# A change to a kernel

A Trainium2 kernel in raw Bass. Each change is traced through the code before it is run; then its result is given, and at the end why.

## The inputs

From the reference program:

~~~python
D_MODEL = 1024
BATCH = 1
SEQ = 1024
DEPTH = 1
HEAD_DIM = 64
SWA_HEADS = 8
SWA_KV_HEADS = 2
SWA_WINDOW = 128
DSA_HEADS = 8
DSA_KV_RANK = 128
IDX_HEADS = 8
IDX_DIM = 64
IDX_TOPK_MAX = 256
DSA_QBLOCK = 128
REL_BUCKETS = 32
REL_MAX_DIST = 128
N_SELF_HEADS = SWA_HEADS + DSA_HEADS
MEM_LEN = 256
MEM_HEADS = 4
MEM_HEAD_DIM = D_MODEL // MEM_HEADS
D_FF = 4 * D_MODEL
DN_ALPHA = (2.0 * DEPTH) ** 0.25
DN_BETA = (8.0 * DEPTH) ** -0.25
LN_EPS = 1e-5
NEG_INF = -1e30
IN_SPLITS = (SWA_HEADS * HEAD_DIM,
             SWA_KV_HEADS * HEAD_DIM,
             SWA_KV_HEADS * HEAD_DIM,
             DSA_HEADS * HEAD_DIM,
             DSA_KV_RANK,
             IDX_HEADS * IDX_DIM,
             IDX_DIM,
             IDX_HEADS)
D_IN = sum(IN_SPLITS)
MIX_WIDTH = (SWA_HEADS + DSA_HEADS) * HEAD_DIM
GRID_W = 64
CTX_LEN = 256
N_MIXERS = 2
M_HEADS = 4
M_DV = D_MODEL // M_HEADS
M_DK = M_DV // 2
M_CHUNK = 128
F_GROUPS = 8
F_GROUP_DIM = D_MODEL // F_GROUPS
def setup_inputs(seed=0):
    out = dict(first_inputs(seed))
    for name, value in second_inputs(seed + 1).items():
        if name != "x":
            out[name + "_2"] = value
    return out
def setup_inputs(seed=0):
    import zlib
    import numpy as np
    out = dict(_drawn_inputs(seed))
    spreads = {}
    factors = {'b_in': 4.199,
     'swa_sinks': 22.079,
     'dsa_kv_norm_g': 6.282,
     'idx_k_ln_g': 5.163,
     'idx_k_ln_b': 8.0,
     'b_o': 2.748,
     'xa_bq': 52.223,
     'xa_bkv': 4.273,
     'xa_bo': 2.711,
     'b_up': 3.939,
     'b_down': 2.961,
     'ffn_conv_b_2': 7.803}
    for name, (base, spread) in spreads.items():
        noise = np.random.default_rng([zlib.crc32(name.encode()), seed]).standard_normal(out[name].shape)
        drawn = base * np.exp(spread * noise) if base else spread * noise
        out[name] = __import__('jax').numpy.asarray(drawn.astype(out[name].dtype))
    for name, factor in factors.items():
        out[name] = (out[name] * factor).astype(out[name].dtype)
    return out
~~~

## The kernel

This version passes the check below. Parts that the changes do not touch are left out, as marked.

~~~python
from contextlib import ExitStack
import numpy as np
import concourse.bass as bass
from concourse import mybir
F32 = mybir.dt.float32
F32R = mybir.dt.float32r
BF16 = mybir.dt.bfloat16
I32 = mybir.dt.int32
ALU = mybir.AluOpType
ACT = mybir.ActivationFunctionType
AX = mybir.AxisListType
P = 128
D = 1024
T = 1024
NT = T // P
KC = D // P
MEM = 256
# ... lines 18 to 29 left out
ALPHA = 2.0 ** 0.25
# ... lines 31 to 52 left out
FT = bases(("vb", 2), ("xt0a", 8), ("qa1", 3), ("xt0b", 8), ("qa2", 5), ("iq", 8), ("ka", 2), ("ukT", 1),
           ("mif", 4), ("qb1", 4), ("qb0a", 2), ("ckT", 4), ("qb0b", 2), ("memT", 4), ("xk", 8), ("xt1", 16), ("xq", 16), ("xt2", 16),
# ... lines 55 to 64 left out
def picking(n):
    return 0 <= n < NT and ORDER[n] >= 2
ADA_SLOTS = sorted([(n, i) for n in (-1, 1) for i in (1, 3, 5, 7)] + [(n, i) for n in (0, 6) for i in range(NH)])
def pick_rounds(n, i):
    g = NH * n + i + NH
    if g < len(FIRST_ROUNDS):
        a = sum(FIRST_ROUNDS[:g])
        return FIRST, a, a + (FIRST_ROUNDS[g] + 1) // 2, a + FIRST_ROUNDS[g]
    m, r = (n + 2, 0) if i == NH - 1 else (n + 1, 4 * i + 4)
    return (m, r, r + 2, r + 4) if picking(m) else None
def shared_jobs(n, i):
# ... lines 76 to 88 left out
    if k > FIRST and picking(k):
# ... lines 90 to 117 left out
def build_program(nc, I, out):
    with ExitStack() as ctx:
# ... lines 120 to 131 left out
        XR, XR_r = sb_twice("x_rows", [P, NT, D])
        XT, XT_r = sb_twice("x_cols", [P, KC, T])
        WB, WB_r = zip(*[sb_twice(f"weights{i}", [P, KC, BW]) for i in range(2)])
        MSK = nc.alloc_sbuf_tensor_at("mask_rows", [P, 2, T], BF16, offset=nc.sbuf_base - 4 * KC * BW)
        Q, Q_r = sb_twice("wide", [P, 8, T])
        ROW = sb("rows", [P, 3, D])
# ... lines 138 to 151 left out
        def view(base, at, shape):
            n = int(np.prod(shape))
            v = base[:, at:at + n]
            if len(shape) == 1:
                return v
            if len(shape) == 2:
                return v.rearrange("p (a b) -> p a b", a=shape[0])
            return v.rearrange("p (a b c) -> p a b c", a=shape[0], b=shape[1])
        def over_last(v, n):
            return v.unsqueeze(2).to_broadcast([v.shape[0], v.shape[1], n])
        def over_mid(v, n):
            return v.unsqueeze(1).to_broadcast([v.shape[0], n, v.shape[1]])
        XTf = XT[:, :, :].rearrange("p a b -> p (a b)")
        XRf = XR[:, :, :].rearrange("p a b -> p (a b)")
        Qf = Q[:, :, :].rearrange("p a b -> p (a b)")
        ROWf = ROW[:, :, :].rearrange("p a b -> p (a b)")
        stf = st[:, :, :].rearrange("p a b -> p (a b)")
        iqT = view(R, 0, (4, T))
        kaT = view(R, 4096, (2, T))
        ikT = view(R, 6144, (T,))
        cT = view(R, 7168, (T,))
        cR = view(R, 8192, (NT, RANK))
        misc = view(R, 9216, (NT, MISC))
        SB = view(EX, 0, (NH, 2 * P))
        LG = view(R, 11840, (2, T))
        PT = view(R, 13888, (16, P))
        RL = view(EX, 2048, (2, T))
# ... lines 179 to 184 stand in the diff
        cnt, need, side, begun, edge, limit, over = [ROWf[:, 2848 + i:2849 + i] for i in range(7)]
        limit_i, over_i = limit.bitcast(I32), over.bitcast(I32)
        QL = view(XTf, 7168, (NH, P))
        WB1f = WB[1][:, :, :].rearrange("p a b -> p (a b)")
        WB0f = WB[0][:, :, :].rearrange("p a b -> p (a b)")
        PS_T = view(WB1f, T, (2, 4, P))
        modr = view(WB1f, 2 * T, (2, 3, ADA_Q))
        adaw = view(WB0f, 0, (2, KC, ADA_W))
        wuk = view(ROWf, 0, (NH, DH))
        wukT = view(ROWf, 512, (4, P))
        wuv = view(ROWf, 1024, (NH, DH))
        mrow = view(ROWf, 1536, (MISC,))
        kvg = view(ROWf, 1864, (RANK,))
        ikg = view(ROWf, 1992, (2, DH))
        far = view(ROWf, 2120, (NH,))
        sink = view(ROWf, 2128, (NH,))
        mx = view(ROWf, 2136, (NH,))
# ... lines 202 to 215 left out
        memT = view(R, 2048, (KC, MEM))
# ... lines 217 to 226 left out
        X_HI = XT_r
        X_LO1 = Q_r
        X_LO2 = [view(v, 0, (KC, BW)) for v in (EX_r[:, :], XR_r[:, :, :].rearrange("p a b -> p (a b)"))]
        H_HI = view(R_r, 0, (4, T))
        H_LO = view(R_r, 4096, (4, T))
        X_LO3 = view(R_r, 0, (KC, T))
        X_LO0 = [view(R_r, at + k * T, (T,)) for at, ks in ((0, 4), (8192, 4)) for k in range(ks)]
        Q_HI, Q_LO = X_HI, X_LO1
# ... lines 235 to 262 left out
        li, lf, bb, uu, tmp, enm, wsr = [view(Qf, i * T, (T,)) for i in range(7)]
        ones = view(Qf, 7 * T, (P,))
        krow = view(Qf, 7 * T + BW, (BW,))
        MM = ROW[:, 0, :]
        SEL = view(ROWf, T, (2 * MH, P))
        KS = view(ROWf, 2 * T, (2, BW))
# ... lines 269 to 272 left out
        qT = view(XRf, 4 * T, (MH, T))
        kT = view(XRf, 0, (MH, T))
# ... lines 275 to 291 left out
        XN = Q
# ... lines 293 to 295 left out
        UU = view(R, 8192, (2, T))
        GG = view(R, 10240, (2, T))
        TC = view(R, 12288, (2, T))
        cw = view(R, 14336, (4, 4))
        XS = view(R, 12288, (4, BW))
        S = {}
        def s(name):
            if name not in S:
                S[name] = sem(name)
            return S[name]
# ... lines 306 to 308 left out
        rows_in, cols_in, own_dve, own_act = s("rows_in"), s("cols_in"), s("own_dve"), s("own_act")
# ... lines 310 to 353 left out
        WO0 = len(blocks)
# ... lines 355 to 412 left out
        def loaded(b):
            return 16 * sum(len(p) for i, (p, _, _) in enumerate(blocks[:b + 1]) if i % 2 == b % 2)
# ... lines 415 to 418 left out
        def _(sp):
            for t in range(NT):
                sp.dma_start(XR[:, t, :], I["x"][0, t * P:t * P + P, :]).then_inc(s(f"x_in{t}"), 16)
                if t == 1:
                    for i, v in enumerate((I["ln_emb_g"], I["ln_emb_b"])):
                        sp.dma_start(ROW[:, i, :], v.partition_broadcast(P)).then_inc(rows_in, 16)
            def load(b):
                if b >= 2:
                    sp.wait_ge(blocks[b - 2][1], blocks[b - 2][2])
                if b in fine:
                    for piece in blocks[b][0]:
                        a, z, src = piece if b < WO0 else (0, cut(WRAW[b % 2], b).shape[2], piece)
# ... lines 431 to 439 left out
            for b in range(WO0):
# ... lines 441 to 449 left out
                job = ("ada", 3 * n + 2)
                sp.wait_ge(u_free[U_BANK[job]], U_AT[job] + 1)
                dst = mods_d[:, ADA_N * n:ADA_N * n + ADA_N].rearrange("r (a q c) -> r a q c", a=3, q=4)
                for q in range(4):
                    sp.dma_start(dst[:, :, q, :], modr[32 * q:32 * q + 2, n % 2, :, :]).then_inc(s(f"mods_out{n % 2}"), 16)
            sp.wait_ge(f_ready, FT["qb0b"] + 2)
            for n in range(NT):
                for j in range(ADA_N // ADA_W * n, ADA_N // ADA_W * (n + 1)):
                    if j >= 2:
                        sp.wait_ge(u_ready, UJ[("ada", j - 2)] + 1)
                    sp.dma_start(adaw[:, j % 2], cols_of(I["ada_w_2"][0], ADA_W * j, ADA_W * j + ADA_W)).then_inc(s(f"ada_in{j % 2}"), 16)
                if n > 0:
                    mods_out(n - 1)
            mods_out(NT - 1)
            load(WO0)
            for j in range(2):
                sp.wait_ge(s(f"mods_out{j}"), 64 * 4)
# ... lines 467 to 472 stand in the diff
            sp.dma_start(memR, I["mem"][0].rearrange("(t p) d -> p t d", p=P)).then_inc(s("mem_in"), 16)
            sp.dma_start(vrow, I["xa_bkv"][0, D:2 * D].partition_broadcast(P)).then_inc(s("mem_in"), 16)
            for b in range(WO0 + 2, XO0 + 2):
                load(b)
            sp.wait_ge(s("x_oe"), NT)
            sp.dma_start(ctxR, I["ctx_2"][0].rearrange("(t p) d -> p t d", p=P)).then_inc(s("ctx_in"), 16)
            sp.wait_ge(s("gw_zero"), 2)
            for gi in range(2):
                for d in range(2):
                    a = 3072 + 8 * d + 4 * gi
                    sp.dma_start(GW[:, :, 64 * gi + 32 * d:64 * gi + 32 * d + 4], cols_of(m_w, a, a + 4)).then_inc(s("gw_in"), 16)
                    sp.dma_start(gb[32 * d:32 * d + 4, gi:gi + 1], I["m_in_b_2"][0, a:a + 4].rearrange("(p c) -> p c", c=1)).then_inc(s("gw_in"), 16)
            load(XO0 + 2)
            load(XO0 + 3)
            with sp.Fori(0, N_UP) as g:
                for j in range(2):
                    sp.wait_ge(t_ready, g * 16 + (TT["down"] - 8 + 8 * j))
# ... lines 490 to 498 left out
            for t in range(NT):
                sp.wait_ge(s("ln_done"), 3 * NT + t + 1)
                sp.dma_start(x_d[:, D * t:D * t + D], XR[:, t, :]).then_inc(s(f"x_kept{t}"), 16)
# ... lines 502 to 504 left out
            for j in range(4):
# ... lines 506 to 508 left out
                sp.dma_start(OB[j % 2], I["m_in_b_2"][0, 2048 + DV * j:2304 + DV * j].partition_broadcast(P)).then_inc(s(f"wo_in{j % 2}"), 16)
# ... lines 510 to 520 left out
            for t in range(NT // 2):
                sp.wait_ge(s("x_new"), t + 1)
                sp.dma_start(x_d[:, D * t:D * t + D], XR[:, t, :]).then_inc(s("x_out2"), 16)
# ... lines 524 to 559 left out
            for t in range(NT):
                sp.wait_ge(s("x_new"), NT + t + 1)
                sp.dma_start(out[0, t * P:t * P + P, :], XR[:, t, :]).then_inc(s("out_done"), 16)
            sp.wait_ge(s("out_done"), 16 * NT)
        @block.tensor
        def _(pe):
# ... lines 566 to 609 left out
            every = slice(None)
# ... lines 611 to 613 left out
            def product_t(n0, b0, x_hi, x_lo, ready=None):
                for j in range(4):
                    w = split_weights(b0 + j)
                    for t in range(NT):
                        if j == 0 and ready:
                            ready(t)
                        product(bank_t(n0 + 8 * j + t)[:, 0:HALF], [(pair(x_hi, x_lo, every, k, slice(t * P, t * P + P)),
# ... lines 621 to 631 left out
            def turn_x0(h):
                pe.wait_ge(s("ln_done"), 4 * h + 4)
                for k in range(KC):
                    o = bank(x0_tile(KC * h + k))
                    for j in range(4):
                        m = pe.transpose(o[:, j * P:j * P + P], XR[:, 4 * h + j, k * P:k * P + P], ident[:, :])
                    m.then_inc(f_ready, 1)
            def column_tile(n, b, c, h):
                w = [cut(v[b % 2], b) for v in (WHI, WLO)]
                product(bank(n)[:, 0:BW], [(pair(*w, every, k, slice(c * P, c * P + P)), (XH0[h][:, k, :], XL0[h][:, k, :]))
# ... lines 642 to 666 left out
            for q, (k0, k1) in enumerate(MI_K):
                split_weights(MI0 + q)
                w = [cut(v[(MI0 + q) % 2], MI0 + q) for v in (WHI, WLO)]
                for t in range(NT):
                    n, at = mi_tile(t), slice(t % 4 * P, t % 4 * P + P)
# ... lines 672 to 695 left out
            pe.wait_ge(f_free, FT["memT"])
            b = ORDER[FIRST]
            for h in range(NH):
                hp = slice(DH * (h % 2), DH * (h % 2) + DH)
# ... lines 700 to 721 left out
            def window_logits(m, e):
                o, c0 = shared(("a_log", m, e)), ORDER[m]
                lo, q = max(c0 - 1, 0), slice(c0 * P, c0 * P + P)
                width, r = (c0 + 1 - lo) * P, e % 2
                hp = slice(DH * r, DH * r + DH)
                for c in (2 * (e // 2), 2 * (e // 2) + 1):
                    ins = pe.matmul(o[:, (c % 2) * 256 + 256 - width:(c % 2) * 256 + 256], lhsT=Q[hp, c, q],
# ... lines 729 to 747 left out
            def index_dots(k, h, c):
                o, hp, b = shared(("ix", k, h, c)), slice(DH * (h % 2), DH * (h % 2) + DH), ORDER[k]
# ... lines 750 to 759 left out
            def latent_query(n, r):
                o, q, hp = shared(("query", n, r)), slice(ORDER[n] * P, ORDER[n] * P + P), slice(DH * r, DH * r + DH)
                for j in range(4):
                    ins = pe.matmul(o[:, j * P:j * P + P], lhsT=wukT[hp, j, :], rhs=Q[hp, 4 + j, q], start=True, stop=True)
                ins.then_inc(u_ready, 1)
            def sparse_logits(g):
# ... lines 766 to 775 left out
                if picking(n):
                    pe.wait_ge(s("picked"), n - FIRST + 1)
                for a in range(0, L, BW):
                    z = min(L, a + BW)
                    o = PS[:, 2 * (g % 2) + a // BW, 0:z - a]
                    ins = pe.matmul(o, lhsT=QL[:, g % NH, :], rhs=cT[:, a:z], start=True, stop=not picking(n))
                    if picking(n):
# ... lines 783 to 829 left out
            product_t(TT["wo"], WO0, Q_HI, Q_LO, lambda t: pe.wait_ge(s("q_lo"), t + 1))
            pe.wait_ge(s("mem_in"), 32)
            for k in range(0, KC, 2):
                o = bank(FT["memT"] + k // 2)
# ... lines 834 to 838 left out
            for j in range(2):
                gemm_f("xk", FT["xk"] + 4 * j, weights(WO0 + 4 + j), range(4), x=memT, halves=1, width=MEM)
            for j in range(2):
                gemm_t(TT["xv"] + 2 * j, weights(WO0 + 6 + j), x=memT, tiles=2)
            transposes("xt1", XR, s("ln_done"), lambda h: NT + 4 * h + 4)
            pe.wait_ge(f_free, FT["xq"])
            for j in range(2):
                for j2 in (2 * j, 2 * j + 1):
                    w = split_weights(XQ0 + j2)
                    for f in range(2):
                        for h in range(2):
                            o = bank(FT["xq"] + 4 * j2 + 2 * f + h)
                            product(o, [(pair(*w, every, k, slice(f * P, f * P + P)),
# ... lines 852 to 855 left out
            def memory_logits(i, heads):
                for h in heads:
                    for kk in range(2):
                        m = pe.matmul(PS[:, 2 * (i % 2) + h // 2, (h % 2) * MEM:(h % 2) * MEM + MEM],
                                      lhsT=Q[:, 2 * h + kk, i * P:i * P + P], rhs=xkT[:, 2 * h + kk, :],
# ... lines 861 to 889 left out
            product_t(TT["xo"], XO0, Q_HI, Q_LO)
            transposes("xt2", XR, s("ln_done"), lambda h: 2 * NT + 4 * h + 4)
            pe.wait_ge(f_free, FT["up"])
            def up1(g):
                for j in range(2):
                    pe.wait_ge(s("w_lo"), g * 4 + (F1 + 1 + j))
                    for f in range(2):
                        for h in range(2):
                            n = FT["up"] + 4 * j + 2 * f + h
                            pe.wait_ge(f_free, g * 8 + (n - 3))
                            product(PS[:, n % 4, :], [(pair(*W_UP[j], every, k, slice(f * P, f * P + P)),
                                                       pair(X_HI, X_LO1, every, k, slice(h * BW, h * BW + BW))) for k in range(KC)]
                                    ).then_inc(f_ready, 1)
            def down1(g, j, t, n):
                pe.wait_ge(t_free, g * 16 + (n - 3))
                product(PS[:, 4 + n % 4, :], [(pair(H_HI, H_LO, every, k, slice(t * P, t * P + P)),
# ... lines 906 to 1019 left out
            transposes("xtm", XR, s("xr_norm"), lambda h: 4 * h + 4)
# ... lines 1021 to 1029 left out
            for n in range(8):
# ... lines 1031 to 1033 left out
                product(bank(FT["mq"] + n)[:, 0:BW],
                        [(pair(*w, every, k, slice(f * P, f * P + P)), (XM_HI[h][:, k, :], XM_LO[:, k, h * BW:h * BW + BW]))
# ... lines 1036 to 1076 left out
            transposes("yT", Q, s("o_y"), lambda h: 1)
# ... lines 1078 to 1085 left out
            def up2_tile(o, part, h, buf):
                return product(o, [(pair(*W_UP[buf], every, k, slice(part * P, part * P + P)),
# ... lines 1088 to 1112 left out
            def terms2(t, ks, c0, buf):
                return [(pair(H_HI, H_LO, every, hidden_slot(c0 + k), slice(t * P, t * P + P)),
# ... lines 1115 to 1150 left out
        def _(act):
# ... lines 1152 to 1157 left out
            def load_rows(*rows):
                for i, v in rows:
                    act.dma_start(ROW[:, i, :], v.partition_broadcast(P)).then_inc(rows_in, 16)
# ... lines 1161 to 1167 left out
            def split_block(b):
                split(b % 2, loaded(b), width_of(b))
# ... lines 1170 to 1177 left out
            def layer_norm(i, beside=None):
                for t in range(NT + 1):
                    if t < NT:
                        tile_root(i, t)
                    if t >= 1:
                        act.wait_ge(s("ln_half"), NT * i + t)
                        act.activation(XR[:, t - 1, :], XR[:, t - 1, :], ACT.Copy, scale=rs[:, t - 1:t]).then_inc(s("ln_scaled"), 1)
                    if beside:
                        beside(t)
# ... lines 1187 to 1189 left out
            def empty(n, out_ap, bias=0.0, scale=1.0, width=BW, rows=P, func=ACT.Identity):
                act.wait_ge(f_ready, n + 1)
                act.activation(out_ap, PS[0:rows, n % 4, 0:width], func, bias=bias, scale=scale).then_inc(f_free, 1)
            def empty_xt(name, scale=None, bias=None):
                for h in range(2):
                    for k in range(KC):
                        o = XT[:, k, BW * h:BW * h + BW]
                        if scale is None:
                            empty(FT[name] + 8 * h + k, o)
                        else:
                            empty(FT[name] + 8 * h + k, o, bias=bias(k), scale=scale(k))
            for g in range(2):
                empty(FT["vb"] + g, vb[0:NH, g, :], width=N_BIAS, rows=NH)
# ... lines 1203 to 1206 left out
            def first_columns(t):
                if t in (3, 5):
                    split_block((t - 3) // 2)
                for i in {6: range(3), 7: range(3, 6), 8: range(6, 8)}.get(t, ()):
                    x0_high(i)
            layer_norm(0, first_columns)
            act.wait_ge(cols_in, 16)
            def column_out(n, name, dst, f, h):
                empty(n, dst[:, f, BW * h:BW * h + BW], bias=cols[:, COLS[name][0] + f:COLS[name][0] + f + 1])
            for f in range(3):
                column_out(FT["qa1"] + f, "qa", Q[:, 0:4, :], f, 0)
# ... lines 1218 to 1223 left out
            act.dma_start(mrow[:, 0:P], I["b_in"][0, 640:768].partition_broadcast(P)).then_inc(s("misc_in"), 16)
            act.dma_start(mrow[:, P:2 * P], I["b_in"][0, 1280:1408].partition_broadcast(P)).then_inc(s("misc_in"), 16)
            act.dma_start(mrow[:, 2 * P:MISC], I["b_in"][0, 1920:1992].partition_broadcast(P)).then_inc(s("misc_in"), 16)
            act.dma_start(kvg, I["dsa_kv_norm_g"][0].partition_broadcast(P)).then_inc(s("misc_in"), 16)
            act.dma_start(ikg[:, 0, :], I["idx_k_ln_g"][0].partition_broadcast(P)).then_inc(s("misc_in"), 16)
            act.dma_start(ikg[:, 1, :], I["idx_k_ln_b"][0].partition_broadcast(P)).then_inc(s("misc_in"), 16)
            act.dma_start(wuk, I["dsa_w_uk"][0].rearrange("h c d -> c h d")).then_inc(s("wuk_in"), 16)
            act.dma_start(wuv, I["dsa_w_uv"][0].rearrange("h c d -> c h d")).then_inc(attn_in, 16)
            act.dma_start(sink, I["swa_sinks"][0].partition_broadcast(P)).then_inc(attn_in, 16)
            for i, (f, h) in enumerate(QA_LAST):
                column_out(FT["qa2"] + i, "qa", Q[:, 0:4, :], f, h)
                if i == 3:
                    split_block(2)
            for f in range(4):
                for h in range(2):
                    column_out(FT["iq"] + 2 * f + h, "iq", iqT, f, h)
                    if (f, h) in ((0, 1), (2, 1)):
                        split_block(3 + f // 2)
            for h in range(2):
                a, z = BW * h, BW * h + BW
                empty(FT["ka"] + h, kaS[:, h, :], bias=cols[:, COLS["ka"][0]:COLS["ka"][1]])
# ... lines 1245 to 1248 left out
                if h == 0:
                    split_block(MI0)
            empty(FT["ukT"], wukT.rearrange("p a b -> p (a b)"))
            split_block(MI0 + 1)
            split_block(MI0 + 2)
# ... lines 1254 to 1256 left out
            split_block(QB0 + 1)
            root(1, 16)
            act.wait_ge(f_ready, FT["qb1"] + 4)
            for f in range(4):
                column_out(FT["qb1"] + f, "qb", Q[:, 4:8, :], f, 1)
# ... lines 1262 to 1269 left out
            for f in range(2):
                column_out(FT["qb0a"] + f, "qb", Q[:, 4:8, :], f, 0)
            for i, dst in ((0, cT), (2, ikT)):
                for h in range(2):
                    empty(FT["ckT"] + i + h, dst[:, BW * h:BW * h + BW])
            for f in range(2):
                column_out(FT["qb0b"] + f, "qb", Q[:, 4:8, :], 2 + f, 0)
# ... lines 1277 to 1283 left out
            def empty_shared(job):
# ... lines 1285 to 1293 left out
                elif kind == "a_out":
                    m, b = ORDER[job[1]], job[2]
                    ins = act.activation(Q[:, b, m * P:m * P + P], o[:, 0:P], ACT.Copy)
# ... lines 1297 to 1299 left out
                elif kind == "d_out":
                    n = ORDER[job[1]]
                    ins = act.activation(Q[:, 4:8, n * P:n * P + P], o.rearrange("p (a b) -> p a b", a=4), ACT.Copy)
# ... lines 1303 to 1322 left out
            for n, i in A_SLOTS:
# ... lines 1324 to 1337 left out
                        act.wait_ge(s("d_t"), g - 1)
                    act.activation(LG[:, g % 2, 0:L], PSf[:, 1024 * (g % 2):1024 * (g % 2) + L], ACT.Exp, bias=nmd[:, i:i + 1],
                                   accum_out=dend[:, i:i + 1]).then_inc(s("d_e"), 1)
                if 0 <= g - 1 < NH * NT:
                    h, L = (g - 1) % NH, (ORDER[(g - 1) // NH] + 1) * P
                    act.wait_ge(s("d_t"), g)
                    if g >= 3:
                        act.wait_ge(s("d_o"), g - 2)
                    act.activation(PT[:, 8 * (h % 2):8 * (h % 2) + L // P, :].rearrange("p a b -> p (a b)"),
                                   PSf[:, 2048:2048 + L], ACT.Copy).then_inc(s("d_te"), 1)
                job("ix0")
                if 0 <= g - 2 < NH * NT:
                    h, n2 = (g - 2) % NH, (g - 2) // NH
                    act.wait_ge(s("d_o"), g - 1)
                    if n2 >= 1:
                        act.wait_ge(u_ready, UJ[("d_out", n2 - 1)] + 1)
                    act.activation(OL[:, h, :], PS[:, 6, 0:P], ACT.Copy).then_inc(s("d_oe"), 1)
                for place in ("ix1", "turned", "ada", "query1"):
# ... lines 1356 to 1376 stand in the diff
            empty_high("xt1", "x1_hi")
            split_block(XQ0 + 1)
            load_rows((0, I["ln2_g"][0]), (1, I["ln2_b"][0]), (2, I["xa_bo"][0]))
            for f in range(KC):
                for h in range(2):
                    empty(FT["xq"] + 2 * f + h, Q[:, f, BW * h:BW * h + BW], bias=cols[:, COLS["xq"][0] + f:COLS["xq"][0] + f + 1])
                    if 2 * f + h in (5, 9, 13):
                        split_block(XQ0 + 2 + (2 * f + h - 5) // 4)
            for i in range(NT + 1):
                if i >= 1:
                    t = i - 1
                    act.wait_ge(s("x_t"), t + 1)
                    act.activation(XPT[:, t % 2, :], PSf[:, 2048 + 1024 * (t % 2):3072 + 1024 * (t % 2)], ACT.Copy).then_inc(s("x_te"), 1)
                if i < NT:
                    act.wait_ge(s("x_m"), i + 1)
                    for h in range(XH):
                        ins = act.activation(XP[:, i % 2, h * MEM:h * MEM + MEM],
                                             PSf[:, 1024 * (i % 2) + h * MEM:1024 * (i % 2) + h * MEM + MEM], ACT.Exp,
                                             bias=xn[:, i % 2, h:h + 1], scale=XD ** -0.5, accum_out=xd[:, i % 2, h:h + 1])
                    ins.then_inc(s("x_p"), 1)
            split_block(XO0 + 1)
            root(2, 2)
            split_block(XO0 + 2)
            split_block(XO0 + 3)
            layer_norm(2)
            empty_high("xt2", "x_hi")
            load_rows((0, I["ln3_g"][0]), (1, I["ln3_b"][0]), (2, I["b_down"][0]))
# ... lines 1404 to 1419 left out
            layer_norm(3)
            rows2_in = s("rows2_in")
            def load_rows2(*rows):
                for dst, v in rows:
                    act.dma_start(dst, v.partition_broadcast(P)).then_inc(rows2_in, 16)
# ... lines 1425 to 1435 left out
            def gate_inputs(name, halves, width):
                act.wait_ge(s("gw_in"), 128)
                for h in range(halves):
                    n, at = FT[name] + h, slice(h * width, h * width + width)
                    act.wait_ge(f_ready, n + 1)
                    mark(act.activation(lf[0:GR, at], PS[64:GM, n % 4, 0:width], ACT.Copy))
                    empty(n, li[0:GR, at], bias=gb[0:GR, 0:1], width=width, rows=GR)
# ... lines 1443 to 1505 left out
            split_block(MQ0)
            act.wait_ge(s("g_t"), 1)
            gates(1, T)
            act.wait_ge(s("g_c"), 1)
            for n in range(8):
                if n % 2 == 0:
                    weights_ctx(n // 2)
                empty(FT["mq"] + n, qT[:, n // 2, BW * (n % 2):BW * (n % 2) + BW],
                      bias=cols[:, COLS["mq"][0] + n // 2:COLS["mq"][0] + n // 2 + 1])
                if n in (1, 5):
                    split_block(MQ0 + 1 if n == 1 else MV0)
            gates_exp(1, T)
            for b in range(MV0 + 1, MO0):
                split_block(b)
            act.wait_ge(s("x_whole"), 4)
            for h in range(MH):
                for half in range(2):
                    empty(FT["kT"] + 2 * h + half, kT[:, h, BW * half:BW * half + BW])
# ... lines 1524 to 1532 left out
            split_block(MO0)
            empty_high("yT", "y_hi", scale=lambda k: cols[:, COLS["m_norm"][0] + k:COLS["m_norm"][0] + k + 1])
            for b in range(MO0 + 1, MO0 + 4):
                split_block(b)
            def new_rows(t):
                u = NT + t
                act.wait_ge(s("x_new"), t + 1)
                mark(act.activation(XN[:, t, :], XR[:, t, :], ACT.Square, accum_out=ve[:, u:u + 1]))
                settled()
                act.activation(sdv[:, u:u + 1], ve[:, u:u + 1], ACT.Sqrt, bias=eps_col, scale=1.0 / D).then_inc(s("x_sd"), 1)
            def scale_rows(t):
                act.wait_ge(s("x_rs"), t + 1)
                act.activation(XN[:, t, :], XR[:, t, :], ACT.Copy, scale=rs[:, NT + t:NT + t + 1]).then_inc(s("xn_act"), 1)
# ... lines 1546 to 1615 left out
        def _(dve):
# ... lines 1617 to 1653 left out
            def layer_norm(i, finish, beside=None):
                for t in range(NT + 1):
                    if t < NT:
                        finish(t)
                        tile_stats(t, XR[:, t, :], LN_EPS, False)
                    if t >= 1:
                        tile_rstd(i, t - 1)
                        dve.scalar_tensor_tensor(XR[:, t - 1, :], XR[:, t - 1, :], mv[:, t - 1, 0:1], ROW[:, 0, :],
                                                 ALU.subtract, ALU.mult).then_inc(s("ln_half"), 1)
                    if beside:
                        beside(t)
            rows2_v = s("rows2_in")
            def first_tile(t):
                if t == 1:
                    dve.wait_ge(rows_in, 32)
                dve.wait_ge(s(f"x_in{t}"), 16)
            def x0_low(i):
                h, k, n = i // KC, i % KC, x0_tile(i)
                dve.wait_ge(s("x0_hi"), i + 1)
                dve.tensor_tensor(XL0[h][:, k, :], PS[:, n % 4, :], XH0[h][:, k, :], ALU.subtract).then_inc(f_free, 1)
# ... lines 1674 to 1676 left out
            layer_norm(0, first_tile, first_columns)
# ... lines 1678 to 1694 left out
            for t in range(NT):
                mark(dve.tensor_scalar(cR[:, t, :], misc[:, t, P:2 * P], rs[:, t:t + 1], None, ALU.mult))
                mark(dve.tensor_scalar(ikn[:, t, 0:DH], misc[:, t, 2 * P:2 * P + DH], mv[:, NT + t, 0:1],
                                       rs[:, NT + t:NT + t + 1], ALU.subtract, ALU.mult))
# ... lines 1699 to 1728 left out
            def pick_mask(m, w, v):
# ... lines 1730 to 1742 left out
                dve.tensor_tensor(MSK[:, m % 2, 0:w], above[:, 0:w], equal[:, 0:w], ALU.subtract).then_inc(s("picked"), 1)
# ... lines 1744 to 1764 left out
            def window_max(m):
# ... lines 1766 to 1774 left out
                dve.tensor_tensor(sd, sink, mx, ALU.subtract).then_inc(s("a_m"), 1)
# ... lines 1776 to 1798 left out
            mark(dve.tensor_tensor(bias[:, NH:2 * NH, :], bias[:, NH:2 * NH, :], over_last(far, 2 * P), ALU.subtract))
            settled()
            for n, i in A_SLOTS:
                g, m = NH * n + i, n + 1
                if 0 <= g < NH * NT:
# ... lines 1804 to 1806 left out
                    near = slice(max(b - 1, 0) * P, L)
                    pair = PSf[:, 1024 * (g % 2):1024 * (g % 2) + L]
                    dve.tensor_tensor(pair[:, near], pair[:, near], bias[:, NH + i, (P if b == 0 else 0):], ALU.add).then_inc(s("d_lb"), 1)
                if 0 <= g < NH * NT:
                    dve.wait_ge(s("d_lb"), g + 1)
                    dve.tensor_reduce(nmd[:, i:i + 1], pair, AX.X, ALU.max, negate=True).then_inc(s("d_m"), 1)
                if n + 2 > FIRST and picking(n + 2):
                    index_sum(n + 2, i)
                if i == 4 and 0 <= m < NT:
                    window_max(m)
                rounds = pick_rounds(n, i)
                if rounds:
                    pick(rounds[0], rounds[1], rounds[2])
                if i < 4 and 0 <= m < NT:
                    window_scores(m, i)
                if 0 <= g < NH * NT:
                    dve.wait_ge(s("d_e"), g + 1)
                    dve.reciprocal(dend[:, i:i + 1], dend[:, i:i + 1]).then_inc(s("d_r"), 1)
                if rounds:
# ... lines 1826 to 1831 stand in the diff
                    for k in range(KC):
                        n = FT[name] + KC * h + k
                        dve.wait_ge(s(sem_), KC * h + k + 1)
                        if scale is None:
                            dve.tensor_tensor(dst[k][:, v], PS[:, n % 4, :], X_HI[:, k, v], ALU.subtract).then_inc(f_free, 1)
                        else:
                            dve.scalar_tensor_tensor(dst[k][:, v], PS[:, n % 4, :], scale(k), X_HI[:, k, v], ALU.mult,
                                                     ALU.subtract).then_inc(f_free, 1)
            def residual(i, name=None):
                dve.wait_ge(rows_in, 32 + 48 * (i + 1))
                for t in range(NT):
                    if name and t % 4 == 0:
                        dve.wait_ge(f_ready, FT[name] + 2 * t + 8)
                    dve.scalar_tensor_tensor(XR[:, t, :], XR[:, t, :], ALPHA, ROW[:, 2, :], ALU.mult,
                                             ALU.add).then_inc(s("resid"), 1)
            def add_tile(name, i, j, t):
                n = TT[name] + 8 * j + t
                dve.wait_ge(s("resid"), NT * i + t + 1)
                dve.wait_ge(t_ready, n + 1)
                v = XR[:, t, HALF * j:HALF * j + HALF]
                ins = dve.tensor_tensor(v, v, PS[:, 4 + n % 4, 0:HALF], ALU.add)
# ... lines 1853 to 1859 stand in the diff
            layer_norm(1, lambda t: add_tile("wo", 0, 3, t))
            dve.wait_ge(s("mem_in"), 32)
            for j in range(2):
                for t in range(2):
                    n = TT["xv"] + 2 * j + t
                    dve.wait_ge(t_ready, n + 1)
                    dve.tensor_tensor(xv[:, t, BW * j:BW * j + BW], PS[:, 4 + n % 4, :], vrow[:, BW * j:BW * j + BW],
                                      ALU.add).then_inc(t_free, 1)
            x_low("xt1", "x1_hi", X_LO0)
            residual(1, "xt1")
            for i in range(NT + 2):
                if i < NT:
                    dve.wait_ge(s("x_s"), i + 1)
                    mark(dve.tensor_reduce(xm[:, i % 2, :], PSf[:, 1024 * (i % 2):1024 * (i % 2) + 1024]
                                           .rearrange("p (a b) -> p a b", a=XH), AX.X, ALU.max))
                    settled()
                    dve.tensor_scalar(xn[:, i % 2, :], xm[:, i % 2, :], -XD ** -0.5, None, ALU.mult).then_inc(s("x_m"), 1)
                if i >= 2:
# ... lines 1878 to 1880 left out
                    q = (slice(None), slice(None), slice(t * P, t * P + P))
                    mark(dve.tensor_copy(Q_HI[q], v))
                    settled()
                    dve.tensor_tensor(Q_LO[q], v, Q_HI[q], ALU.subtract).then_inc(s("x_oe"), 1)
# ... lines 1885 to 1921 left out
            layer_norm(2, lambda t: add_tile("xo", 1, 3, t))
            x_low("xt2", "x_hi", [X_LO1[:, k, :] for k in range(KC)])
            residual(2, "xt2")
            dve.wait_ge(s("resid"), 3 * NT)
            def split_hidden(g):
                for m in range(8):
                    dve.wait_ge(s("squared"), g * 8 + (m + 1))
                    at = (slice(None), m // 2, slice(BW * (m % 2), BW * (m % 2) + BW))
                    dve.tensor_copy(H_HI[at], RU[:, m % 4, :]).then_inc(s("h_hi"), 1)
                    dve.wait_ge(s("h_hi"), g * 8 + (m + 1))
                    dve.tensor_tensor(H_LO[at], RU[:, m % 4, :], H_HI[at], ALU.subtract).then_inc(s("hidden1"), 1)
            def add_down(g, m):
                dve.wait_ge(t_ready, g * 16 + (TT["down"] + m + 1))
                v = XR[:, m % 8, BW * (m // 8):BW * (m // 8) + BW]
# ... lines 1936 to 1942 left out
            def finish_down(t):
                at = TT["down"] + 16 * G
                for i, (t2, j) in enumerate(LAST_TILES):
# ... lines 1946 to 1948 left out
                    v = XR[:, t2, BW * j:BW * j + BW]
                    dve.tensor_tensor(v, v, PS[:, 4 + (at + i) % 4, :], ALU.add).then_inc(t_free, 1)
                dve.wait_ge(t_free, at + LAST_ADDS[t][-1] + 1)
            layer_norm(3, finish_down)
# ... lines 1953 to 1955 left out
            dve.wait_ge(s("ln_half"), 4 * NT)
            mark(dve.memset(MM[0:GR, :], 0.0))
            mark(dve.memset(MMc[0:GR, :], 0.0))
            for t in range(NT):
                dve.wait_ge(s("ln_done"), 3 * NT + t + 1)
                stats(t, XR[:, t, :], 2)
            mean_square(NT, RMS_EPS)
            rstd(NT, 3)
            for t in range(NT):
                dve.wait_ge(s(f"x_kept{t}"), 16)
                dve.tensor_scalar(XR[:, t, :], XR[:, t, :], rs[:, t:t + 1], None, ALU.mult).then_inc(s("xr_norm"), 1)
            g = slice(0, GR)
# ... lines 1968 to 1970 left out
            def gates_abs(i, w):
# ... lines 1972 to 1974 left out
                dve.scalar_tensor_tensor(bb[g, 0:w], tmp[g, 0:w], 2.0, lf[g, 0:w], ALU.mult, ALU.subtract).then_inc(s("g_a"), 1)
            def gates_sum(i, w, steps):
                dve.wait_ge(s("g_l"), i + 1)
                mark(dve.tensor_tensor(lf[g, 0:w], tmp[g, 0:w], enm[g, 0:w], ALU.subtract))
# ... lines 1979 to 1983 left out
                mark(dve.tensor_tensor(uu[g, 0:w], li[g, 0:w], bb[g, 0:w], ALU.subtract))
# ... lines 1985 to 1989 left out
            def gates_max(steps, MM, first, last):
                for k in range(first, last, 2):
# ... lines 1992 to 1995 left out
                    for e, (c, d) in enumerate(steps[k:k + 2]):
# ... lines 1997 to 2002 left out
                        r = slice(32 * d, 32 * d + 4)
                        mark(dve.tensor_tensor(to, bb[r, last:last + 1], MM[r, last:last + 1], ALU.add))
                    settled()
            def gates_end(w, MM):
                mark(dve.tensor_tensor(tmp[g, 0:w], bb[g, 0:w], MM[g, 0:w], ALU.add))
                for d in range(2):
                    r = slice(32 * d, 32 * d + 4)
                    end = MM[r, 0:w].rearrange("p (a b) -> p a b", b=P)[:, :, (0 if d else P - 1)]
                    ins = dve.tensor_tensor(lf[r, 0:w].rearrange("p (a b) -> p a b", b=P), uu[r, 0:w].rearrange("p (a b) -> p a b", b=P),
                                            over_last(end, P), ALU.subtract)
# ... lines 2013 to 2029 left out
            def scan():
                for j, (c, d) in enumerate(X_STEPS):
# ... lines 2032 to 2060 left out
                    for h in range(MH):
                        o = Q[:, c, DV * h:DV * h + DV]
# ... lines 2063 to 2094 left out
            def head_stats(k):
                t = O_TILES[k]
                dve.wait_ge(s("m_h"), 9 + k)
                for h in range(MH):
                    mark(dve.bn_stats(st[:, MH * t + h, :], Q[:, t, DV * h:DV * h + DV]))
# ... lines 2100 to 2103 left out
                u = slice(MH * t, MH * t + MH)
# ... lines 2105 to 2107 left out
            def head_rstd(k):
                u = slice(MH * O_TILES[k], MH * O_TILES[k] + MH)
                dve.wait_ge(s("o_sd"), k + 1)
                mark(dve.reciprocal(rs[:, u], sdv[:, u]))
            def apply_gates(j):
# ... lines 2113 to 2116 left out
                for k, h in todo:
                    t = O_TILES[k]
                    v = Q[:, t, DV * h:DV * h + DV]
# ... lines 2120 to 2144 left out
            gates_abs(1, T)
            values("cv", VX, 2)
            gate_columns(2, 4, 0)
            for i, (c, d) in enumerate(CTX_STEPS):
                for h in range(MH):
                    state_step(i, d, h)
                if i == 0:
                    gates_sum(1, T, X_STEPS)
# ... lines 2153 to 2156 left out
                else:
                    gates_end(T, MM)
# ... lines 2159 to 2182 left out
            def branch_scale(i, t):
                tile_rstd(i, t)
                dve.scalar_tensor_tensor(Q[:, t, :], Q[:, t, :], rs[:, t:t + 1], ROW[:, 0, :], ALU.mult, ALU.mult).then_inc(s("b_norm"), 1)
            def copy_out(j, t):
                n, at = TT["mout"] + 8 * j + t, slice(HALF * j, HALF * j + HALF)
                dve.wait_ge(t_ready, n + 1)
                mark(dve.bn_stats(st[:, 4 * t + j, :], PS[:, 4 + n % 4, 0:HALF]))
                dve.tensor_tensor(Q[:, t, at], PS[:, 4 + n % 4, 0:HALF], ROW[:, 0, at], ALU.mult).then_inc(t_free, 1)
# ... lines 2191 to 2195 left out
            def add_gated(t):
                tile_rstd(4, t)
                dve.wait_ge(t_free, TT["mout"] + 24 + t + 1)
                dve.scalar_tensor_tensor(XR[:, t, :], Q[:, t, :], rs[:, t:t + 1], XR[:, t, :], ALU.mult, ALU.add).then_inc(s("x_new"), 1)
# ... lines 2200 to 2202 left out
            def scale_rows(t):
                dve.wait_ge(s("x_rs"), t + 1)
                dve.tensor_scalar(XN[:, t, :], XR[:, t, :], rs[:, NT + t:NT + t + 1], None, ALU.mult).then_inc(s("xn_dve"), 1)
            def split_columns(i):
# ... lines 2207 to 2214 left out
                dve.tensor_tensor(X_LO2[h][:, k, :], XS[:, i % 4, :], hi, ALU.subtract).then_inc(s("xf_lo"), 1)
# ... lines 2216 to 2245 left out
            def add_down2(g, n, t, j):
                dve.wait_ge(t_ready, g * 16 + (n + 1))
                v = Q[:, t, BW * j:BW * j + BW]
# ... lines 2249 to 2258 left out
            def split_hidden2(g, c):
# ... lines 2260 to 2263 left out
                dve.tensor_tensor(H_LO[:, at, :], TC[:, c % 2, :], H_HI[:, at, :], ALU.subtract).then_inc(s("hidden"), 1)
# ... lines 2265 to 2287 left out
            for t in range(NT + 1):
                if t < NT:
                    for i in LAST_ADDS[t]:
                        add_down2(0, base + i, *LAST_TILES[i])
                    dve.wait_ge(t_free, base + LAST_ADDS[t][-1] + 1)
                    tile_stats(t, Q[:, t, :], RMS_EPS, True)
                if t >= 1:
                    branch_scale(5, t - 1)
        @block.gpsimd
        def _(pool):
            pool.memset(relb[0:NB + 1, :], 1.0).then_inc(s("relb_one"), 1)
            pool.memset(ident[:, :], 0.0).then_inc(s("pool_c"), 1)
            pool.wait_ge(s("pool_c"), 1)
            pool.affine_select(out=ident[:, :], in_=ident[:, :], compare_op=ALU.not_equal, fill=1.0, base=0,
                               pattern=[[-1, P]], channel_multiplier=1).then_inc(s("ident_ok"), 1)
            def low(buf, at, width=4 * BW):
                pool.wait_ge(s("w_hi"), at)
                pool.tensor_tensor(WLO[buf][:, 0:width], WRAW[buf][:, 0:width], WHI[buf][:, 0:width], ALU.subtract).then_inc(s("w_lo"), 1)
            def low_block(b):
                low(b % 2, split_count(b), width_of(b))
# ... lines 2308 to 2315 stand in the diff
                        beside(t)
            def first_low(t):
                if t in (3, 5):
                    a = P * (t // 4)
                    raw, hi, lo = (cut(v, 0)[:, :, a:a + P] for v in (WRAW[0], WHI[0], WLO[0]))
                    pool.wait_ge(s("w_hi"), 1)
                    pool.tensor_tensor(lo, raw, hi, ALU.subtract).then_inc(s("w_lo_first" if t == 3 else "w_lo"), 1)
            offset(0, first_low)
            for b in range(1, QB0):
                low_block(b)
            pool.wait_ge(s("w_hi"), split_count(QB0))
            pool.tensor_tensor(WLO[QB0 % 2][:, :], QB_RAW, WHI[QB0 % 2][:, :], ALU.subtract).then_inc(s("w_lo"), 1)
            low_block(QB0 + 1)
            def causal(m):
                pool.wait_ge(s("ix_s"), NH * (m - FIRST + 1))
                v = score[:, m % 2, ORDER[m] * P:ORDER[m] * P + P]
                pool.affine_select(out=v, in_=v, compare_op=ALU.is_ge, fill=NEG, base=0,
                                   pattern=[[-1, P]], channel_multiplier=1).then_inc(s("ix_c"), 1)
            causal(FIRST)
            for m in range(NT):
                if m > FIRST and picking(m):
                    causal(m)
                w0 = P if ORDER[m] == 0 else 0
                pool.wait_ge(s("a_d"), m + 1)
# ... lines 2340 to 2351 stand in the diff
            for b in range(XQ0, XO0 + 2):
                low_block(b)
            pool.wait_ge(s("x_oe"), NT)
            pool.memset(GW, 0.0).then_inc(s("gw_zero"), 1)
            pool.memset(gb[0:GR, :], 0.0).then_inc(s("gw_zero"), 1)
            low_block(XO0 + 2)
            low_block(XO0 + 3)
            offset(2)
            pool.wait_ge(s("x_oe"), NT)
            for i in range(4):
                pool.memset(RU[:, i, :], 0.0).then_inc(s("hidden1"), 1)
            with pool.Fori(0, N_UP) as g:
                def square(m):
                    pool.wait_ge(f_free, g * 8 + (FT["up"] + m + 1))
                    v = RU[:, m % 4, :]
                    pool.tensor_tensor(v, v, v, ALU.mult).then_inc(s("squared"), 1)
                low(0, g * 4 + (F1 + 1))
                for m in (0, 1):
# ... lines 2370 to 2391 left out
            for i in range(4):
                h, k = i // 2, slice(4 * (i % 2), 4 * (i % 2) + 4)
                pool.wait_ge(f_ready, FT["mg"] + h + 1)
                pool.wait_ge(s("xm_hi"), i + 1)
                v = (slice(None), k, slice(h * BW, h * BW + BW))
                pool.tensor_tensor(XM_LO[v], XT[v], XM_HI[h][:, k, :], ALU.subtract).then_inc(s("xm_lo"), 1)
            low_block(MQ0)
            pool.wait_ge(s("g_c"), 1)
            pool.wait_ge(t_free, TT["mv"])
            for i, (c, d) in enumerate(CTX_STEPS):
# ... lines 2402 to 2405 left out
                if i == 1:
                    low_block(MQ0 + 1)
            low_block(MV0)
# ... lines 2409 to 2411 left out
            for b in range(MV0 + 1, MO0):
                low_block(b)
            for t in MK_LAST:
                pool.wait_ge(f_ready if t < 4 else t_ready, m_tile(2, t) + 1)
                v = (slice(None), slice(None), slice(t * P, t * P + P))
# ... lines 2417 to 2429 left out
            def add_branch():
                for t in range(NT):
                    pool.wait_ge(s("b_norm"), t + 1)
                    pool.tensor_tensor(XR[:, t, :], XR[:, t, :], Q[:, t, :], ALU.add).then_inc(s("x_new"), 1)
            for b in range(MO0, MO0 + 4):
                low_block(b)
# ... lines 2436 to 2439 left out
            pool.tensor_tensor(WLO[1][:, :], G0_RAW, WHI[1][:, :], ALU.subtract).then_inc(s("w_lo"), 1)
# ... lines 2441 to 2445 left out
            pool.memset(Q[:, :, :], 0.0).then_inc(s("y_zero"), 1)
# ... lines 2447 to 2467 left out
def host_layout(inputs):
    a = {k: np.ascontiguousarray(v) for k, v in inputs.items() if np.asarray(v).size}
    def col(v):
        return v.reshape(-1, P).T
# ... lines 2472 to 2492 left out
def kernel(**inputs):
# ... lines 2494 to 2499 left out
    out = nc.dram_tensor("out_dram", (1, T, D), F32, kind="ExternalOutput").ap()
# ... lines 2501 to 2503 left out
~~~

## The check

Each version is built for the chip and then run in the instruction-level simulator with its race detector on. The run must end, and the outputs must be finite and agree with the reference within bounds. A version can fail by a data race, a semaphore race, a deadlock, NaN or inf, wrong values, a read of memory that it has not written, or a refusal by the build. The simulator fills memory that was never written with NaN and refuses most reads of bytes that still belong to an earlier tile.

## Change 1, to the kernel above

~~~diff
--- before.py
+++ after.py
@@ -179,6 +179,7 @@
         bias = view(XTf, 0, (16, 2 * P))
         OL = view(XTf, 4096, (NH, P))
         score = view(XTf, 5120, (2, T))
+        out_row = view(XTf, 5120, (T,))
         above = ROWf[:, 0:512].bitcast(BF16)
         equal = ROWf[:, 1536:2048].bitcast(BF16)
         order = ROWf[:, 2336:2848].bitcast(BF16)
@@ -467,6 +468,8 @@
             for i, (row, part) in enumerate(((0, 0), (0, 1), (0, 3), (0, 4), (1, 0), (1, 1))):
                 sp.dma_start(modc[:, i, :], mods_d[row, D * part:D * part + D].rearrange("(k p) -> p k", p=P),
                              allow_slow_non_contiguous=True).then_inc(s("modc_in"), 16)
+            sp.wait_ge(s("picked"), sum(map(picking, range(NT))))
+            sp.dma_start(out_row, I["b_o"][0].partition_broadcast(P)).then_inc(rows_in, 16)
             for b in U_COUNT:
                 sp.wait_ge(u_free[b], U_COUNT[b])
             load(WO0 + 1)
@@ -1356,21 +1359,24 @@
                     job(place)
                 if i == 4 and 0 <= n + 1 < NT:
                     window_exp(n + 1)
-            split_block(WO0)
+                if (n, i) == (NT - 1, 4):
+                    split_block(WO0)
             for b in U_COUNT:
                 act.wait_ge(u_free[b], U_COUNT[b])
+            act.wait_ge(s("resid"), NT)
             for t in range(NT):
                 act.activation(Q_HI[:, :, t * P:t * P + P], Q[:, :, t * P:t * P + P], ACT.Copy).then_inc(s("q_hi"), 1)
-                if t == 1:
-                    split_block(WO0 + 1)
+            split_block(WO0 + 1)
             for j in range(2):
                 act.wait_ge(s(f"mods_out{j}"), 64 * 4)
-            load_rows((0, I["ln1_g"][0]), (1, I["ln1_b"][0]), (2, I["b_o"][0]))
+            load_rows((0, I["ln1_g"][0]), (1, I["ln1_b"][0]))
             split_block(WO0 + 2)
             split_block(WO0 + 3)
-            layer_norm(1)
-            for k in range(0, KC, 2):
-                empty(FT["memT"] + k // 2, memT[:, k:k + 2, :].rearrange("p a b -> p (a b)"))
+            def memory_columns(t):
+                if t == 5:
+                    for k in range(0, KC, 2):
+                        empty(FT["memT"] + k // 2, memT[:, k:k + 2, :].rearrange("p a b -> p (a b)"))
+            layer_norm(1, memory_columns)
             for f in range(KC):
                 empty(FT["xk"] + f, xkT[:, f, :], bias=cols[:, COLS["xk"][0] + f:COLS["xk"][0] + f + 1], width=MEM)
             split_block(XQ0)
@@ -1826,6 +1832,14 @@
                     pick(rounds[0], rounds[2], rounds[3])
                 if i == 5 and 0 <= m < NT:
                     window_sum(m)
+                if n == NT - 1:
+                    if i == 0:
+                        dve.wait_ge(rows_in, 32 + 16)
+                    dve.scalar_tensor_tensor(XR[:, i, :], XR[:, i, :], ALPHA, out_row, ALU.mult, ALU.add).then_inc(s("resid"), 1)
+            for t in range(NT):
+                v = (slice(None), slice(None), slice(t * P, t * P + P))
+                dve.wait_ge(s("q_hi"), t + 1)
+                dve.tensor_tensor(Q_LO[v], Q[v], Q_HI[v], ALU.subtract).then_inc(s("q_lo"), 1)
             def x_low(name, sem_, dst, scale=None):
                 for h in range(2):
                     v = slice(BW * h, BW * h + BW)
@@ -1853,7 +1867,6 @@
                 ins.then_inc(t_free, 1)
                 if j == 3:
                     dve.wait_ge(t_free, n + 1)
-            residual(0)
             for j in range(3):
                 for t in range(NT):
                     add_tile("wo", 0, j, t)
@@ -2308,8 +2321,8 @@
             def offset(i, beside=None):
                 pool.wait_ge(rows_in, 32 + 48 * i)
                 for t in range(NT):
-                    if i == 0:
-                        pool.wait_ge(s("ln_half"), min(t + 2, NT))
+                    if i < 3:
+                        pool.wait_ge(s("ln_half"), NT * i + min(t + 2, NT))
                     pool.wait_ge(s("ln_scaled"), NT * i + t + 1)
                     pool.tensor_tensor(XR[:, t, :], XR[:, t, :], ROW[:, 1, :], ALU.add).then_inc(s("ln_done"), 1)
                     if beside:
@@ -2340,12 +2353,7 @@
                 for h in (0, 4):
                     pool.tensor_tensor(SB[:, h:h + 4, w0:], SB[:, h:h + 4, w0:], over_last(den[:, h:h + 4], 2 * P - w0), ALU.mult).then_inc(s("a_r"), 1)
             low_block(WO0)
-            for t in range(NT):
-                pool.wait_ge(s("q_hi"), t + 1)
-                v = (slice(None), slice(None), slice(t * P, t * P + P))
-                pool.tensor_tensor(Q_LO[v], Q[v], Q_HI[v], ALU.subtract).then_inc(s("q_lo"), 1)
-                if t == 1:
-                    low_block(WO0 + 1)
+            low_block(WO0 + 1)
             low_block(WO0 + 2)
             low_block(WO0 + 3)
             offset(1)
~~~

### Trace

1. The diff, in order.
   - Views: adds `out_row`, XTf[5120:6144], the first half of `score`.
   - SP: after the `modc` DMAs, a wait on `picked`, then a DMA of `b_o` into `out_row`, `rows_in` +16.
   - ACT: `split_block(WO0)` moves to slot (7, 4). A wait `resid` ≥ 8 is added before the Q_HI copies. `split_block(WO0 + 1)` moves after them. `load_rows` drops from three rows to two. The memT evictions move into `layer_norm(1)` at t == 5.
   - DVE: the residual tiles run in slots (7, 0..7) using `out_row`, and the Q_LO subtractions arrive from Pool. `residual(0)` goes.
   - Pool: `offset` waits on `ln_half` for i = 0, 1, 2. The Q_LO work goes.

2. Does `out_row` destroy a live score? It covers score slot 0 only. SP waits for every `picked` increment, and each comes from the DVE instruction that ends `pick_mask`, after the score reads of that pick. QL starts at 7168, OL at 4096 and ends at 5120, bias ends at 4096. All are clear of 5120..6143. Closed.

3. Can the DVE wait at (7, 0) deadlock against SP? SP first needs `mods_out(7)`, job ("ada", 23). ADA_SLOTS has 4 + 4 + 8 + 8 = 24 entries, the last at (6, 7), one slot before (7, 0). `load(WO0)` needs an older block released. The masks are all picked before n = 7, since the picks serve a later n. Nothing printed needs DVE at (7, 0) first. Closed.

4. `rows_in` arithmetic. The opening gives 2 × 16 = 32. `out_row` makes 48, and DVE waits 32 + 16 = 48. The two ACT rows make 80, which is what Pool `offset(1)` asks: 32 + 48. The ln2 load brings 128, and `residual(1)` asks 32 + 96 = 128. Could an ACT row meet the wait for 48? ACT issues `load_rows` after `resid` ≥ 8, and `resid` follows the 48 wait on DVE. The counts hold and that wait is unambiguous.

5. Does Q_HI trample `out_row`? Q_HI is XT_r, the same bytes. ACT waits `resid` ≥ 8. The increments in slots (7, 0) to (7, 7) are eight, the last after the last read of `out_row`. Closed. The bias reads on DVE precede the last of those increments in its queue.

6. Q_LO on DVE: each t waits `q_hi` ≥ t + 1 and writes Q in place over bytes ACT has finished reading; PE waits `q_lo` ≥ t + 1. Both inputs are SBUF tensors starting at partition 0, so the start quadrants match. The sum of `q_lo` is 8 as before. `low_block(WO0 + 1)` on Pool waits on `w_hi`, and ACT reaches that split after its eight copies without needing Pool. No cycle.

7. memT at t == 5: ACT has by then issued root 5 and waited `ln_half` ≥ 8 + 5. PE must finish the last wo product, j = 3, t = 7, which needs the bank of t = 3 freed, and DVE did that at its step 3. DVE may go on to steps 6 and 7 as roots allow. PE then reaches the memT transposes, so ACT is released. Closed.

8. Pool `offset(1)`: waits `ln_half` ≥ 8 + min(t + 2, 8). At t = 0 this is 10, and at t = 7 it is 16. DVE's second `ln_half` needs finish(2) and root 1 from ACT. ACT needs no `ln_done` inside the loop. At t = 5 ACT stops for memT, which step 7 showed does not need Pool's offset. `offset(2)` is the same with base 16. No cycle.

9. What left with `residual(0)`? Its first line is `dve.wait_ge(rows_in, 32 + 48 * (i + 1))`, that is 80 for i = 0. It served `b_o` in ROW[:, 2, :], but also ln1_g in ROW[:, 0, :], loaded by the same `load_rows`. Who reads ROW[:, 0, :] next? DVE `layer_norm(1, ...)` at t = 1: `scalar_tensor_tensor(XR[:, 0, :], ..., ROW[:, 0, :], ALU.subtract, ALU.mult)`. Does any remaining wait cover the load?
   - The last DVE wait on `rows_in` is 48, met by `out_row` before ACT even issues ln1_g.
   - `finish` is `add_tile("wo", 0, 3, t)`: it waits on `resid`, `t_ready` and `t_free`, none of which speaks of that DMA.
   - PE's path to `t_ready` goes through `q_lo`, `w_lo` and the weight splits. Pool waits for `rows_in` ≥ 80 only in `offset(1)`, after its low blocks, and its output `ln_done` is not waited by DVE before `ln_half`.
   - ACT issues the two DMAs and goes on to splits and `tile_root`. Issuing is not completion: the Trainium skill's DMA page says only the full semaphore increment means the data has landed.
   - The body of `tile_rstd` is left out. For i = 0 `first_tile` supplies the 32 wait and for i = 2 `residual(1)` supplies 128, so the printed pattern places this wait outside `layer_norm`.

   Thus the DMA write of ROW[:, 0, :] and the DVE read in `layer_norm(1)` have no ordering edge. It may well land in time, since 32 products stand between, but timing is not an edge for a race detector.

10. Remaining places. ROW[:, 1, :] is read only by Pool, after 80. The write side of ROW rows 0 and 1 over `above`, `equal`, wukT and wuv follows `resid` ≥ 8 and the `u_free` waits. The early `split_block(WO0)` writes WHI[0], whose placement is left out; it is not judged.

11. Weighing: counts, aliases and cycles close. The one open access is ln1_g, written by ACT's DMA and read by DVE with the 80 wait removed. The lack of an edge holds on every schedule. Values would probably be right, so the forecast is a data race report on ROW[:, 0, :].

Verdict before the run: it fails with a data race (chance of passing: 9 in 100).

### Result

The version failed with a data race.

~~~text
RaceCondition: Single-core race (core 0)
READ(rows) without proper synchronization with prior op WRITE(rows) that updates rows_in to 64, but this READ only waited on rows_in >= 48. The prior op is SDMA packets on HWDGE queue of Activation (qActDynamicHW) engines 0,1,2,3,4,5,6,7,8,9,10,11,12,13,14,15 (#17 on engine 0).
Prior Instruction I-13840 : ACT DMACopy wait:S[mods_out1]>=256 out=[dt.float32@rows_set:[[3072, 128], [1, 1024]]] in=[dt.float32@in_ln1_g_dram_set:[[0, 128], [1, 1024]]] queue=qActDynamicHW mode=Copy oob_is_err=True cce_op=AluOpType.bypass single_packet=False ant_dge_precooked=True  update:S[rows_in]+=16
Current Instruction I-17385 : DVE TensorScalarPtr wait:S[own_dve]>=757 out=[dt.float32@x_rows_set:[[8192, 128], [1, 1024]]] in=[dt.float32@x_rows_set:[[8192, 128], [1, 1024]], dt.float32@mean_var_set:[[64, 128], [1, 1]], dt.float32@rows_set:[[3072, 128], [1, 1024]]] op0=AluOpType.subtract reverse0=False op1=AluOpType.mult reverse1=False apply_transpose=False is_tensor_scalar_addr=False is_scalar_tensor_tensor=True is_tensor_tensor_scan=False negate_second_output=False  update:S[ln_half]++1
~~~

## Trying a fix

Step 9 found it. The WRITE is I-13840, ACT's DMA of `ln1_g`, taking `rows_in` from 48 to 64; the READ is I-17385 on DVE, the subtract and multiply in `layer_norm(1, ...)`, covered only by the earlier wait for 48. Removing `residual(0)` dropped its wait for 80.

~~~diff
--- before.py
+++ after.py
@@ -1871,4 +1871,5 @@
                 for t in range(NT):
                     add_tile("wo", 0, j, t)
+            dve.wait_ge(rows_in, 32 + 48)
             layer_norm(1, lambda t: add_tile("wo", 0, 3, t))
             dve.wait_ge(s("mem_in"), 32)
~~~

The count is 32 + 16 + 32 = 80, so DVE reads ROW[:, 0, :] only after both ACT rows landed; 64 could mix increments of the two. ACT issues them without needing `layer_norm(1)`, so no cycle appears. The ln2 rows follow `ln_half` 16, hence this wait. `layer_norm(2)` already has 128 from `residual(1)`. The remaining risk is a later fault that the stop hid, such as the moved memT evictions or left-out placements; it looks small. Chance of passing: 88 in 100.

The patched version passed the check.

The run confirms that, in the simulator, the wait for 80 cures the missing order, and no second fault appeared; the patched version was not run on a chip. All the moves of change 1 stay. The wait holds DVE only from the last column block on, so the adds for j < 3 may still run beside the row loads. The try's counts hold, and no further place shows the slip: `residual(1)` and `residual(2)` keep theirs.

## Why change 1 failed

The message gives the missing edge: the read must be ordered after the completion of the DMA that wrote the row. The two row DMAs share `rows_in` and can be in flight together, so on a chip only the count of both, 80, shows that either has landed. Before the change, `residual(0)` supplied that for every row of `load_rows` at once.

A chip lacks the order too. DVE consumes 26 of the 32 output products before the first read (24 for j < 3, then t = 0 and 1 of j = 3), which probably makes a stale read unlikely in practice; not run.

The trace in hindsight. The forecast was right, and by the reported cause. Step 9 decided it. Recounted, 32 + 16 = 48, 48 + 32 = 80 and 80 + 48 = 128 hold, as do the 24 ADA slots and the 10 and 16 in step 8. Step 9's "32 products stand between" is miscounted: the first read of `ROW[:, 0, :]` comes at loop trip 1, after `finish(0)` and `finish(1)`, so DVE has consumed only 24 + 2 = 26 products by then, and nothing printed keeps the first of them from preceding the load. This does not touch the missing edge. Step 10's "writes WHI[0]" rests on the parity of `WO0`, which is not printed. Steps 3, 6 and 7 rest partly on left-out waits in `load`, `split` and `product_t`. The patched version, with only the wait added, settles those doubts for the simulator. The race message settles the unseen body of `tile_rstd`, which supplied no such edge.

To carry over. When a helper call is removed because its arithmetic moved elsewhere, list the waits inside it and find every later access, on that engine or ordered through it, that relied on them, including accesses to other rows loaded under the same semaphore; each needs some other order after its writer, or the wait back.
